# A change to a kernel

A Trainium2 kernel in raw Bass. Each change is traced through the code before it is run; then its result is given, and at the end why.

## The inputs

From the reference program:

~~~python
D_MODEL = 1024
BATCH = 1
SEQ = 1024
DEPTH = 1
DEC_BATCH = 8
DEC_SEQ = 16
PAST_LEN = 256
CHUNK = 64
N_META = 16
Q_BLOCK = 128
RWKV_HEAD_DIM = 64
RWKV_WIDTH = D_MODEL // 2
RWKV_HEADS = RWKV_WIDTH // RWKV_HEAD_DIM
DECAY_LORA = 64
AAA_LORA = 64
GATE_LORA = 128
DECAY_SCALE = 0.6065306597126334
V_HEAD = 64
MLA_WIDTH = D_MODEL - RWKV_WIDTH
MLA_HEADS = MLA_WIDTH // V_HEAD
Q_LORA = 384
KV_LORA = 256
QK_NOPE = 64
QK_ROPE = 32
ATTN_SCALE = (QK_NOPE + QK_ROPE) ** -0.5
ROPE_THETA = 10000.0
MIX_WIDTH = RWKV_WIDTH + MLA_WIDTH
C_RWKV = 3 * RWKV_WIDTH + DECAY_LORA + AAA_LORA + GATE_LORA
C_MLA = Q_LORA + KV_LORA + QK_ROPE
C_IN = C_RWKV + C_MLA
D_FF = 4 * D_MODEL
LN_EPS = 1e-5
RMS_EPS = 1e-6
GN_EPS = 64e-5
DEEPNORM_ALPHA = (2.0 * DEPTH) ** 0.25
DEEPNORM_BETA = (8.0 * DEPTH) ** -0.25
NEG_INF = -1e30
kernel_name = 'hymba_rwkv7_mla_streaming_encoder_step'
~~~

The reference program's inputs, by name, type and shape:

~~~text
x_prompt: float32 [1, 1024, 1024]
x_sample: float32 [8, 16, 1024]
cache_mla_latent: float32 [1, 8, 256, 256]
cache_mla_rope: float32 [1, 8, 256, 32]
state_rwkv: float32 [1, 8, 8, 64, 64]
state_shift: float32 [1, 8, 1, 1792]
meta_tokens: float32 [16, 1024]
ln_in_g: float32 [1024]
ln_in_b: float32 [1024]
w_in: float32 [1, 1024, 2464]
mu_shift: float32 [1, 1792]
w_decay_up: float32 [1, 64, 512]
decay_base: float32 [1, 512]
w_aaa_up: float32 [1, 64, 512]
aaa_base: float32 [1, 512]
w_gate_up: float32 [1, 128, 512]
k_k: float32 [1, 512]
k_a: float32 [1, 512]
r_k: float32 [1, 512]
gn_g: float32 [1, 512]
gn_b: float32 [1, 512]
q_norm_g: float32 [1, 384]
w_qb: float32 [1, 384, 768]
kv_norm_g: float32 [1, 256]
w_kvb: float32 [1, 256, 1024]
mla_out_g: float32 [1, 512]
w_out: float32 [1, 1024, 1024]
ln1_g: float32 [1, 1024]
ln1_b: float32 [1, 1024]
w_up: float32 [1, 1024, 4096]
w_down: float32 [1, 4096, 1024]
ln2_g: float32 [1, 1024]
ln2_b: float32 [1, 1024]
~~~

## The kernel

This version passes the check below. Parts that the changes do not touch are left out, as marked.

~~~python
from contextlib import ExitStack
import numpy as np
import concourse.bass as bass
from concourse import mybir
F32 = mybir.dt.float32
F32R = mybir.dt.float32r
I32 = mybir.dt.int32
ALU = mybir.AluOpType
ACT = mybir.ActivationFunctionType
X = mybir.AxisListType.X
P = 128
D = 1024
# ... lines 13 to 88 left out
def phase_project(nc, io, M):
    with ExitStack() as ctx:
# ... lines 91 to 98 left out
        stats, mean, rstd, tmp = sb("a_st", [P, 2, 12]), sb("a_mv", [P, 2, 2]), sb("a_rs", [P, 2]), sb("a_t", [P, 2])
# ... lines 100 to 238 left out
        def _(dve):
# ... lines 240 to 244 left out
            def moments(batch):
                w0, w1 = batch
                for w in range(w0, w1):
# ... lines 248 to 251 left out
                    step(dve.bn_aggr(mean[0:n, t, 0:2], stats[0:n, t, 0:12]))
            def scales(batch):
                w0, w1 = batch
                n, m = max(tokens(w)[1] for w in range(w0, w1)), w1 - w0
                step(dve.tensor_scalar(mean[0:n, 0:m, 1], mean[0:n, 0:m, 1], LN_EPS, None, ALU.add))
                rsqrt(dve, step, rstd[0:n, 0:m], mean[0:n, 0:m, 1], tmp[0:n, 0:m])
            def norm(w, t):
# ... lines 259 to 261 left out
                step(dve.scalar_tensor_tensor(h[0:n, :], h[0:n, :], mean[0:n, t, 0:1], g_row[0:n, :],
# ... lines 263 to 275 left out
            norm(0, 0)
# ... lines 277 to 281 left out
            norm(1, 0)
            for batch in BATCHES[2:]:
# ... lines 284 to 287 left out
                norm(w0, 0)
                norm(w0 + 1, 1)
# ... lines 290 to 354 left out
def phase_mlp(nc, io):
    with ExitStack() as ctx:
# ... lines 357 to 372 left out
        mean, rstd = sb("c_mv", [P, BLK, 2]), sb("c_rs", [P, BLK])
# ... lines 374 to 382 left out
        LATE = 4
# ... lines 384 to 471 left out
        def _(pool):
# ... lines 473 to 480 left out
            def shift(T, kind):
# ... lines 482 to 495 left out
            for T in range(N_TILE - BLK):
                scale(T, "h1")
                shift(T, "h1")
            for b in range(N_BLK):
                first, kind = (N_TILE - BLK, "h1") if b == 0 else (BLK * (b - 1), "y")
                for f in range(NF):
                    square(NF * b + f)
                    if 5 <= f < 5 + 2 * BLK:
# ... lines 504 to 506 left out
                        else:
                            shift(T, kind)
# ... lines 509 to 580 left out
        def _(dve):
# ... lines 582 to 617 left out
            def moments(T, kind):
# ... lines 619 to 622 left out
                step(dve.bn_aggr(mean[:, t, 0:2], stats[:, t, 0:12]))
            def scales(t0, t1):
                step(dve.tensor_scalar(mean[:, t0:t1, 1], mean[:, t0:t1, 1], LN_EPS, None, ALU.add))
                rsqrt(dve, step, rstd[:, t0:t1], mean[:, t0:t1, 1], tmp[:, t0:t1])
            def normalise(T, kind):
                t = T % BLK
                dve.tensor_scalar(of(T), of(T), mean[:, t, 0:1], rstd[:, t:t + 1], ALU.subtract, ALU.mult)\
# ... lines 630 to 634 left out
            def beside(b, f):
# ... lines 636 to 665 left out
            for U in range(N_UNIT):
                b, f = divmod(U, NF)
                first = turned(BLK * (b + 1), True)[0]
                if f < NF - 1:
# ... lines 670 to 673 left out
                    if f <= 2 * BLK:
                        beside(b, f)
# ... lines 676 to 685 left out
            def finish(T):
                t, x = T % BLK, of(T)
                step(dve.scalar_tensor_tensor(x, x, mean[:, t, 0:1], rows["ln2_g"][:, :], ALU.subtract, ALU.mult))
# ... lines 689 to 696 left out
            finish(T)
# ... lines 698 to 701 left out
            finish(T + 1)
            finish(T + 2)
# ... lines 704 to 830 left out
                    for U in range(e - LATE, e):
                        pe.wait_ge(S("relu"), U - 1)
                        up(b, U, U % 2)
                        if U == e - LATE:
                            down(U - 1, (U - 1) % 2)
                    for t in range(BLK):
                        for U in range(e - LATE, e):
                            if t == 0:
                                down_wait(U)
                            last = down_part(t, slot_of(U), final=U == e - 1)
                            if t == BLK - 1:
                                last.then_inc(S("row_used"), 1)
CHUNK = 64
HALF = -0.5 * DECAY
LEVELS = {META: 3, P: 5}
N_CONST = 6
C_LOWER, C_UPPER, C_UPPER_EQ, C_IDENT, C_UPPER_16, C_EQ_TWICE = range(N_CONST)
C_PAIR = C_LOWER
def heads(ap, width=HD):
    return ap.rearrange("p (h d) -> p h d", d=width)
class Jobs:
    def __init__(self, S, banks, tag):
        self.S, self.banks, self.tag, self.number = S, banks, tag, {}
    def fill(self, pe, name):
        q = len(self.number)
        assert name not in self.number, name
        self.number[name] = q
        if q >= len(self.banks):
            pe.wait_ge(self.S(f"{self.tag}_taken{q % len(self.banks)}"), q // len(self.banks))
        return self.banks[q % len(self.banks)]
    def filled(self, last):
        last.then_inc(self.S(f"{self.tag}_filled"), 1)
    def take(self, eng, name):
        eng.wait_ge(self.S(f"{self.tag}_filled"), self.number[name] + 1)
        return self.banks[self.number[name] % len(self.banks)]
    def taken(self, last, name):
        last.then_inc(self.S(f"{self.tag}_taken{self.number[name] % len(self.banks)}"), 1)
        return self.S(f"{self.tag}_taken{self.number[name] % len(self.banks)}"), self.number[name] // len(self.banks) + 1
    def wait_filled(self, eng, name):
        eng.wait_ge(self.S(f"{self.tag}_filled"), self.number[name] + 1)
    def wait_taken(self, eng, name):
        q = self.number[name]
        eng.wait_ge(self.S(f"{self.tag}_taken{q % len(self.banks)}"), q // len(self.banks) + 1)
ROWS_EARLY = (("k_k", W), ("k_a", W), ("r_k", W), ("gn_g", W), ("gn_b", W), ("kv_norm_g", KV_LORA), ("mla_out_g", W))
def mix_weights(sb):
    M = {
        "const": sb("m_const", [P, N_CONST, P]),
        "cvec": sb("m_cvec", [P, 8]),
        "ind": sb("m_ind", [P, 10]),
        "wdec": sb("m_wdec", [LORA + 1, W]),
        "waaa": sb("m_waaa", [LORA + 1, W]),
        "wgate": sb("m_wgate", [P, W]),
        "w_qb": sb("m_wqb", [P, Q_LORA // P, HEADS * QH]),
        "w_kvb": sb("m_wkvb", [P, 2, HEADS * 2 * HD]),
        "mu": sb("m_mu", [P, C_RWKV]),
        "ring": sb("m_ring", [P, 6, D]), "pr0": sb("m_pr0", [P, C_IN]), "pr": sb("m_pr", [P, C_IN]),
    }
    M["mixed"] = M["ring"][:, 4, :]
    for r, width in ROWS_EARLY:
        M[r] = sb(f"m_{r}", [P, width])
    return M
def mix_weights_late(sb):
    M = {n: sb(f"m_{n}", [P, W]) for n in ("a", "kt", "gate", "bonus", "gate0", "bonus0", "zr", "SA")}
    M.update({
        "q_norm_g": sb("m_q_norm_g", [P, Q_LORA]), "prev": sb("m_prev", [P, 4 * W]),
        "table": sb("m_table", [P, 2 * ROPE]), "wl": sb("m_wl", [P, PAIRS, DEC_B]), "upper_eq_16": sb("m_upper_eq_16", [P, P]),
        "c": sb("m_c", [P, KV_LORA]), "kr": sb("m_kr", [P, ROPE]), "qn": sb("m_qn", [P, Q_LORA]),
    })
    return M
def mix_loads(io, M):
    return [
        (M["const"][:, :, :], io["const"].rearrange("m p n -> p m n")),
        (M["cvec"][:, :], io["cvec"]), (M["ind"][:, :], io["ind"]),
        (M["wdec"][0:LORA, :], io["w_decay_up"][0]), (M["wdec"][LORA:LORA + 1, :], io["decay_base"]),
        (M["waaa"][0:LORA, :], io["w_aaa_up"][0]), (M["waaa"][LORA:LORA + 1, :], io["aaa_base"]),
        (M["wgate"][:, :], io["w_gate_up"][0]),
        (M["w_qb"][:, :, :], io["w_qb"][0].rearrange("(k p) n -> p k n", p=P)),
        (M["w_kvb"][:, :, :], io["w_kvb"][0].rearrange("(k p) n -> p k n", p=P)),
        (M["mu"][:, :], bcast(io["mu_shift"][0])),
    ] + [(M[r][:, :], bcast(io[r][0])) for r, _ in ROWS_EARLY]
# ... lines 911 to 923 stand in the diff
    steps += [("turn_sides", 0, None), ("turn", 0, None)]
    for i in range(count):
        beside = [[(s, i - 1, None) for s in (norm[m] if i > 1 else [])]
# ... lines 927 to 937 stand in the diff
            late = [step for step in beside[v] if step[0] in LATE[vector]]
# ... lines 939 to 944 stand in the diff
            steps += [("scan_z", i, c)] + attend("weights", v) + [("scan_sa", i, c)] + pair(v)
            steps += attend("score", v + 1) + [("scan_s", i, c)]
            if c == 0:
                steps += [step for piece in beside[levels:] for step in piece]
            v += 1
        steps += [("merge_meta", i, None)] * (i > 0)
        steps += [("turn_sides", i + 1, None)] * (i + 1 < count)
        steps += [("merge_out", i, None)] * (i > 0)
        steps += [("turn", i + 1, None)] * (i + 1 < count)
        steps += [("merge_turn", i, None)] * (i > 0)
    return [(s, i, v) for s, i, v in steps if i >= EARLY or s not in ("shift_diff", "shift")]
def phase_mix_prompt(nc, io, M):
    with ExitStack() as ctx:
        def sb(name, shape, dt=F32):
            return ctx.enter_context(nc.sbuf_tensor(name, shape, dt))
        def psum(name, shape):
            return ctx.enter_context(nc.psum_tensor(name, shape, F32))
        S = Semaphores(nc, io["semaphores"], "b_")
        pr = [M["pr0"], M["pr"]]
        prev = M["prev"]
        w_inc, w_inv, w_ex, kk = (prev[:, W * m:W * m + W] for m in range(4))
        table = M["table"]
        laT, lgT = sb("b_laT", [LORA + 1, 2, P]), sb("b_lgT", [P, P])
        td, tmp = sb("b_td", [P, W]), sb("b_tmp", [P, W])
        la, lg = tmp[:, 0:LORA], tmp[:, LORA:LORA + P]
        a_, kt_ = ([sb(f"b_{n}0", [P, W]), M[n]] for n in ("a", "kt"))
        gate_, bonus_ = ([M[f"{n}0"], M[n]] for n in ("gate", "bonus"))
        wl_ = [sb(f"b_wl{i}", [P, PAIRS, 2]) for i in range(2)]
        KT, RT = sb("b_KT", [P, PAIRS, P]), sb("b_RT", [P, PAIRS, P])
        khBT = M["ring"][:, 5, :]
        khT, BT = (khBT[:, W * m:W * m + W].rearrange("p (k n) -> p k n", k=PAIRS) for m in range(2))
        q = khBT[:, 0:HEADS * QH].rearrange("p (h d) -> p h d", d=QH)
        qt = khBT[:, HEADS * QH:HEADS * (QH + ROPE)].rearrange("p (h d) -> p h d", d=ROPE)
        BTn = td[:, :].rearrange("p (k n) -> p k n", k=PAIRS)
        IA, XA, F = (sb(f"b_{n}", [P, HEADS, CHUNK]) for n in ("IA", "XA", "F"))
        XC, QP = (sb(f"b_{n}", [P, 2, HEADS, CHUNK]) for n in ("XC", "QP"))
        X0, CM, QM, PM = XC[:, 0], XC[:, 1], QP[:, 0], QP[:, 1]
        zr, SA = M["zr"], M["SA"]
        state = sb("b_state", [P, PAIRS, HD])
        mixed = M["mixed"]
        ssq = sb("b_ssq", [P, 4])
        qn, c, kr, krt = M["qn"], M["c"], M["kr"], sb("b_krt", [P, ROPE])
        cT = sb("b_cT", [P, 2, P])
        qT = sb("b_qT", [QH + 1, HEADS, P])
        kTall = sb("b_kT", [QH + 1, HEADS, PROMPT])
        vall, vmeta, vbd = sb("b_v", [P, SEQ // P, W]), mixed[0:META, 0:W], sb("b_vbd", [P, W])
        Pb = [M["ring"][:, i, :] for i in range(2)]
        PTb = [M["ring"][:, 2 + i, :].rearrange("p (k n) -> p k n", n=P) for i in range(2)]
        OT = sb("b_OT", [P, PAIRS, P])
        qnT = sb("b_qnT", [P, 3, P])
        sm, pm = sb("b_sm", [P, HEADS, META]), sb("b_pm", [P, HEADS, META])
        pmT = sm[:, :, :].rearrange("p h m -> p (h m)")
        SC = psum("b_SC", [P, SEQ])
        O = psum("b_O", [P, PAIRS, P])
        ZY = psum("b_ZY", [P, 1024]).rearrange("p (g x k d) -> p g x k d", g=2, x=2, k=PAIRS)
        Z, Y = ZY[:, :, 0], ZY[:, :, 1]
        J = Jobs(S, [psum(f"b_R{i}", [P, 512]) for i in range(3)], "b")
        ident = M["const"][:, C_IDENT, :]
        upper, upper_eq = (M["const"][:, m, :] for m in (C_UPPER, C_UPPER_EQ))
        low_c, up_c = (M["const"][:, C_PAIR, CHUNK * m:CHUNK * m + CHUNK] for m in range(2))
        eq_c, twice_c = (M["const"][:, C_EQ_TWICE, CHUNK * m:CHUNK * m + CHUNK] for m in range(2))
        NP = len(TILES) - 1
        stat = sb("b_stat", [P, 80])
        n2, rk, t8, bs, mu8, v8, rs8, mm, rs, rsm = (stat[:, 8 * m:8 * m + 8] for m in range(10))
        mxc, nb = sb("b_mx", [P, 8]), sb("b_nb", [P, 8])
        ms, rs2, t2 = sb("b_ms", [P, 4]), sb("b_rs2", [P, 4]), sb("b_t2", [P, 4])
        den = sb("b_den", [P, 8])
        block = ctx.enter_context(nc.Block())
        def bc(ap8, n):
            return ap8[0:n, :].unsqueeze(2).to_broadcast([n, HEADS, HD])
        def rows_of(n, c):
            return slice(CHUNK * c, CHUNK * c + min(n, CHUNK))
        def by_pair(row):
            return row.rearrange("p (k g d) -> p g k d", k=PAIRS, g=2)
        def four(bank, n, rows=None):
            return bank[0:(n if rows is None else rows), 0:4 * n].rearrange("p (k n) -> p k n", k=4)
        def chunk_no(i, c_):
            return 0 if i == 0 else 2 * i - 1 + c_
        def wait_shifted(eng, i):
            if i >= EARLY:
# ... lines 1025 to 1031 left out
        def _(pe):
# ... lines 1033 to 1067 left out
            for step, i, v in schedule():
# ... lines 1069 to 1076 left out
                if step == "turn_latent":
# ... lines 1078 to 1087 left out
                if step == "turn_lora":
# ... lines 1089 to 1115 left out
                if step == "latent_keys":
# ... lines 1117 to 1126 left out
                if step == "latent_rest":
# ... lines 1128 to 1283 left out
                    pe.wait_ge(S("ot_out"), i)
                    turns("OT", lambda b: [(b[:, P * k:P * k + P], OT[:, k, :]) for k in range(PAIRS)])
        @block.sync
        def _(sp):
            def load(i):
                t0, n = TILES[i]
                if i >= EARLY:
                    sp.wait_ge(S("state_ready"), chunk_no(i - 1, 0) + 1)
                    sp.wait_ge(S("bonus_ready"), i - 1)
                    sp.dma_start(pr[i % 2][0:n, :], io["p"][1 + t0:1 + t0 + n, :]).then_inc(S(f"pr_landed{i % 2}"), 16)
                    for name in ("KT", "RT", "khT", "BT"):
                        if (i - 1, name) in J.number:
                            J.wait_filled(sp, (i - 1, name))
                if i:
                    sp.wait_ge(S("kr_ready"), i)
                    if i >= 2:
                        sp.wait_ge(S("q_ready"), i - 1)
                if i == NP:
                    sp.wait_ge(S("shift_copied"), 16 * len(shifts))
                if i >= EARLY:
                    sp.dma_start(prev[0:n, 0:C_RWKV], io["p"][t0:t0 + n, 0:C_RWKV] if i < NP else io["prev"])\
                      .then_inc(S("prev_landed"), 16)
                sp.dma_start(table[0:n, :], io["table"][t0:t0 + n, :]).then_inc(S("table_landed"), 16)
            def store_mix(i):
                t0, n = TILES[i]
                sp.wait_ge(S("rw_out"), i)
                sp.wait_ge(S("at_out"), i)
                sp.dma_start(io["mix"][t0 - META:t0 - META + n, :], mixed[:, :]).then_inc(S("mix_stored"), 16)
            load(0)
            sp.dma_start(M["q_norm_g"][:, :], bcast(io["q_norm_g"][0])).then_inc(S("q_norm_landed"), 16)
            rows = io["p"][1 + PROMPT:1 + TOKENS, 0:C_RWKV].rearrange("(b t) c -> b t c", b=DEC_B)
            before = io["prev"].rearrange("(b t) c -> b t c", b=DEC_B)
            shifts = [(before[:, 1:DEC_T, :], rows[:, 0:DEC_T - 1, :]), (before[:, 0, :], io["state_shift"][0, :, 0, :]),
                      (io["o_shift_s"][0, :, 0, :], rows[:, DEC_T - 1, :]),
                      (io["o_shift_p"][0, 0], io["p"][PROMPT:PROMPT + 1, 0:C_RWKV])]
            for i in range(NP):
                t0, n = TILES[i]
                sp.wait_ge(S("c_ready"), i + 1)
                sp.dma_start(io["o_lat_p"][0, 0, t0:t0 + n, :], c[0:n, :]).then_inc(S("c_stored"), 16)
                sp.wait_ge(S("kr_ready"), i + 1)
                sp.dma_start(io["o_rope_p"][0, 0, t0:t0 + n, :], kr[0:n, :]).then_inc(S("kr_stored"), 16)
                load(i + 1)
                if i == 0:
                    sp.wait_ge(S("vbd_zero"), 1)
                    J.wait_taken(sp, (0, "v"))
                    for h in range(HEADS):
                        sp.dma_start(vbd[META * h:META * h + META, HD * h:HD * h + HD], vmeta[:, HD * h:HD * h + HD])\
                          .then_inc(S("vbd_ready"), 16)
                if i >= 2:
                    store_mix(i - 1)
                if i == 2:
                    for dst, src in shifts:
                        sp.dma_start(dst, src).then_inc(S("shift_copied"), 16)
                if i == 3:
                    sp.dma_start(M["upper_eq_16"][:, :], io["masks"][1]).then_inc(S("masks_landed"), 16)
            sp.wait_ge(S("state_ready"), chunk_no(NP - 1, 1) + 2)
            sp.dma_start(io["o_state_p"].rearrange("(g p) v -> p g v", p=P), state[:, :, :]).then_inc(S("state_stored"), 16)
            sp.wait_ge(S("state_stored"), 16)
            sp.wait_ge(S("c_stored"), 16 * NP)
            sp.wait_ge(S("kr_stored"), 16 * NP)
            sp.wait_ge(S("mix_stored"), 16 * (NP - 2))
            sp.wait_ge(S("shift_copied"), 16 * len(shifts))
            sp.wait_ge(S("masks_landed"), 16)
        @block.gpsimd
        def _(pool):
            step = Steps(pool, S("pool_step"))
            for s, i, v in schedule():
                t0, n = TILES[i]
                p_ = pr[i % 2]
                r_, k_, v_ = (p_[0:n, W * m:W * m + W] for m in range(3))
                a, kt, gate, bonus, wl = a_[i % 2], kt_[i % 2], gate_[i % 2], bonus_[i % 2], wl_[i % 2]
                if s == "shift_diff":
                    pool.wait_ge(S("sh_diff"), i + 1 - EARLY)
                    pool.tensor_tensor(prev[0:n, 0:C_RWKV], prev[0:n, 0:C_RWKV], M["mu"][0:n, :], ALU.mult).then_inc(S("sh_mu"), 1)
                if s == "turn" and i:
                    pool.wait_ge(S("q_ready"), i)
                    if i >= 2:
                        pool.wait_ge(S("scored"), HEADS * (i - 1))
                        past = kTall[QH:QH + 1, :, t0 + CHUNK - P:t0]
                        pool.memset(past, 0.0).then_inc(S("past_set"), 1)
# ... lines 1364 to 1370 stand in the diff
                        pool.wait_ge(S("kr_stored"), 16 * i)
                        J.wait_taken(pool, (i - 1, "cT"))
                    x = p_[0:n, C_IN - ROPE:C_IN]
                    cos, sin = table[0:n, 0:ROPE], table[0:n, ROPE:2 * ROPE]
                    step(pool.tensor_tensor(krt[0:n, 0:16], x[:, 16:32], sin[:, 0:16], ALU.mult))
                    step(pool.tensor_tensor(krt[0:n, 16:32], x[:, 0:16], sin[:, 16:32], ALU.mult))
                    step(pool.tensor_tensor(kr[0:n, :], x, cos, ALU.mult))
                    pool.tensor_tensor(kr[0:n, :], kr[0:n, :], krt[0:n, :], ALU.add).then_inc(S("kr_ready"), 1)
                if s == "lora_up" and i == 0:
                    pool.memset(vbd[:, :], 0.0).then_inc(S("vbd_zero"), 1)
                    pool.wait_ge(S("vbd_zero"), 1)
                    pool.memset(kTall[QH:QH + 1, :, :], 0.0).then_inc(S("later_clear"), 1)
                    pool.wait_ge(S("later_clear"), 1)
                if s == "lora_up":
                    J.wait_taken(pool, (i, "aaa"))
                    pool.tensor_scalar(a[0:n, :], a[0:n, :], 0.5, 0.5, ALU.mult, ALU.add).then_inc(S("a_ready"), 1)
                if s == "key_squares":
                    wait_shifted(pool, i)
                    if i == 1:
                        pool.wait_ge(S("KT_src"), 1)
                        pool.wait_ge(S("b_ready"), 1)
                    pool.tensor_tensor(kk[0:n, :], k_, M["k_k"][0:n, :], ALU.mult).then_inc(S("kk0_ready"), 1)
                if s == "keys":
                    pool.wait_ge(S("kt_ready"), i + 1)
                    if i >= 3:
                        pool.wait_ge(S("rw_out"), i - 2)
                    step(pool.tensor_tensor(bonus[0:n, :], r_, kt[0:n, :], ALU.mult))
                    pool.tensor_tensor(bonus[0:n, :], bonus[0:n, :], M["r_k"][0:n, :], ALU.mult).then_inc(S("rb_ready"), 1)
                if s == "products":
                    pool.wait_ge(S("kk_ready"), i + 1)
                    pool.tensor_tensor(a[0:n, :], kk[0:n, :], a[0:n, :], ALU.mult).then_inc(S("b_ready"), 1)
                    pool.wait_ge(S("bs_ready"), i + 1)
                    step(pool.tensor_tensor(heads(bonus[0:n, :]), heads(v_), bc(bs, n), ALU.mult))
                    pool.tensor_tensor(bonus[0:n, :], bonus[0:n, :], M["gn_b"][0:n, :], ALU.add).then_inc(S("bonus_ready"), 1)
                if s == "latent_rest" and i:
                    J.wait_taken(pool, (i, "q", 0))
                    J.wait_taken(pool, (i, "q", 1))
                    cos = table[:, 0:ROPE].unsqueeze(1).to_broadcast([P, HEADS, ROPE])
                    sa = table[:, ROPE:ROPE + 16].unsqueeze(1).to_broadcast([P, HEADS, 16])
                    sb_ = table[:, ROPE + 16:2 * ROPE].unsqueeze(1).to_broadcast([P, HEADS, 16])
                    step(pool.tensor_tensor(qt[:, :, 0:16], q[:, :, NOPE + 16:QH], sa, ALU.mult))
                    step(pool.tensor_tensor(qt[:, :, 16:32], q[:, :, NOPE:NOPE + 16], sb_, ALU.mult))
                    step(pool.tensor_tensor(q[:, :, NOPE:QH], q[:, :, NOPE:QH], cos, ALU.mult))
                    pool.tensor_tensor(q[:, :, NOPE:QH], q[:, :, NOPE:QH], qt, ALU.add).then_inc(S("q_ready"), 1)
                if s == "variance":
                    pool.wait_ge(S("yn_ready"), i)
# ... lines 1417 to 1423 stand in the diff
                if s == "squares":
                    wait_rows(act, i)
                    if i:
                        act.wait_ge(S("sq_read"), i)
                        act.wait_ge(S("kk_ready"), i)
                    for m, (c0, width) in enumerate(((C_RWKV, Q_LORA), (C_RWKV + Q_LORA, KV_LORA))):
                        act.activation(tmp[0:n, 0:width], p_[0:n, c0:c0 + width], ACT.Square,
                                       accum_out=ssq[0:n, m:m + 1]).then_inc(S("ssq_ready"), 1)
                        act.wait_ge(S("ssq_ready"), 2 * i + m + 1)
                if s == "turn_latent":
                    bank = J.take(act, (i, "cT"))
                    act.activation(cT[:, :, 0:n], bank[:, 0:2 * n].rearrange("p (k n) -> p k n", k=2), ACT.Copy)\
                       .then_inc(S("cT_out"), 1)
                    src = bank[NOPE:QH, 2 * n:3 * n].unsqueeze(1).to_broadcast([ROPE, HEADS, n])
                    J.taken(act.activation(kTall[NOPE:QH, :, t0:t0 + n], src, ACT.Copy), (i, "cT"))
                    if i:
                        bank = J.take(act, (i, "qnT"))
                        J.taken(act.activation(qnT[:, :, :], bank[:, 0:3 * n].rearrange("p (k n) -> p k n", k=3),
                                               ACT.Copy), (i, "qnT"))
                        J.wait_taken(act, (i, "cT"))
                if s == "lora":
                    wait_shifted(act, i)
                    act.activation(la[0:n, :], p_[0:n, 3 * W:3 * W + LORA], ACT.Tanh).then_inc(S("la_ready"), 1)
                    act.activation(lg[0:n, :], p_[0:n, 3 * W + 2 * LORA:C_RWKV], ACT.Tanh, scale=0.5)\
                       .then_inc(S("lg_tanh"), 1)
                    act.wait_ge(S("lg_tanh"), i + 1)
                    act.activation(lg[0:n, :], lg[0:n, :], ACT.Copy, scale=0.5, bias=0.5).then_inc(S("la_ready"), 1)
                if s == "turn_lora":
                    bank = J.take(act, (i, "loraT"))
                    act.activation(laT[0:LORA, :, 0:n], bank[0:LORA, 0:2 * n].rearrange("p (k n) -> p k n", k=2),
                                   ACT.Copy).then_inc(S("laT_out"), 1)
                    J.taken(act.activation(lgT[:, 0:n], bank[:, 2 * n:3 * n], ACT.Copy), (i, "loraT"))
                if s == "lora_up":
                    if i:
                        J.wait_filled(act, (i - 1, "XC", 1))
                    if i >= 2:
                        act.wait_ge(S("state_ready"), chunk_no(i - 1, 0) + 1)
                    if i >= 3:
                        act.wait_ge(S("rw_out"), i - 2)
                    for name, dst in (("dec", td), ("aaa", a)):
                        bank = J.take(act, (i, name))
                        J.taken(act.activation(dst[0:n, :], bank[0:n, :], ACT.Tanh, scale=0.5), (i, name))
                    bank = J.take(act, (i, "gate"))
                    J.taken(act.activation(gate[0:n, :], bank[0:n, :], ACT.Copy), (i, "gate"))
                if s == "decay":
                    if i == 1:
                        J.wait_filled(act, (0, "KT"))
                        act.wait_ge(S("BT_src"), 1)
                    bank = J.take(act, (i, "inc"))
                    inc, inv, ex, col = (0, 1, 2, 4 if i == 0 else 3) if i < NP else (5, 6, 7, 4)
                    act.activation(w_inc[0:n, :], bank[0:n, :], ACT.Exp, scale=HALF, bias=M["cvec"][0:n, inc:inc + 1])\
                       .then_inc(S("winc_ready"), 1)
                    J.taken(act.activation(w_inv[0:n, :], bank[0:n, :], ACT.Exp, scale=-HALF,
                                           bias=M["cvec"][0:n, inv:inv + 1]), (i, "inc"))
                    bank = J.take(act, (i, "ex"))
                    J.taken(act.activation(w_ex[0:n, :], bank[0:n, :], ACT.Exp, scale=HALF,
                                           bias=M["cvec"][0:n, ex:ex + 1]), (i, "ex"))
                    bank = J.take(act, (i, "total"))
                    to, m = (wl, 2) if i < NP else (M["wl"], DEC_B)
                    J.taken(act.activation(to[:, :, :], bank[:, 0:PAIRS * m].rearrange("p (g c) -> p g c", g=PAIRS), ACT.Exp,
                                           scale=HALF, bias=M["cvec"][:, col:col + 1]), (i, "total"))
                if s == "key_squares":
                    act.wait_ge(S("kk0_ready"), i + 1)
                    act.activation(tmp[0:n, :], kk[0:n, :], ACT.Square).then_inc(S("kksq_ready"), 1)
                if s == "latent_rest":
                    bank = J.take(act, (i, "v"))
                    dst = vall[:, i - 1, :] if i else vmeta
                    J.taken(act.activation(dst, bank[0:n, :], ACT.Copy), (i, "v"))
                    if i:
                        for g in range(2):
                            bank = J.take(act, (i, "q", g))
                            J.taken(act.activation(q[:, 4 * g:4 * g + 4, :],
                                                   bank[:, 0:4 * QH].rearrange("p (h d) -> p h d", d=QH), ACT.Copy),
                                    (i, "q", g))
                if s == "turn_sides":
                    bank = J.take(act, (i, "KT"))
                    J.taken(act.activation(KT[:, :, 0:n], four(bank, n, P), ACT.Copy), (i, "KT"))
                if s == "turn":
                    bank = J.take(act, (i, "BT"))
                    act.activation(BT[:, :, 0:n], four(bank, n, P), ACT.Copy).then_inc(S("BTp_out"), 1)
# ... lines 1504 to 1518 left out
                if s == "mean":
# ... lines 1520 to 1553 left out
                if s == "finish":
# ... lines 1555 to 1560 left out
        def _(dve):
            step = Steps(dve, S("dve_step"))
            dve.memset(laT[LORA:LORA + 1, :, :], 1.0).then_inc(S("ones_set"), 1)
            for s, i, v in schedule(vector=True):
# ... lines 1565 to 1568 left out
                if s == "shift_diff":
# ... lines 1570 to 1573 left out
                if s == "shift":
# ... lines 1575 to 1578 left out
                if s == "norm":
# ... lines 1580 to 1596 left out
                if s == "keys":
# ... lines 1598 to 1601 left out
                if s == "key_norm":
# ... lines 1603 to 1607 left out
                if s == "products":
# ... lines 1609 to 1621 left out
                if s == "latent_keys" and i == 0:
# ... lines 1623 to 1631 left out
                if s == "latent_keys":
# ... lines 1633 to 1692 left out
                if s == "mean":
# ... lines 1694 to 1698 left out
                if s == "variance":
# ... lines 1700 to 1704 left out
                if s == "gate_out":
# ... lines 1706 to 1734 left out
                if s == "finish":
# ... lines 1736 to 1744 left out
def sample_steps(engine):
    def plain(*names):
        return [(n, None) for n in names]
    def request(v, beside=()):
        return [("score", v + 2), ("weights", v + 1), ("context", v)] + plain(*beside)
    if engine == "tensor":
        steps = plain("turn_latent", "turn_a", "queries", "turn_b", "gram_x", "turn_queries", "gram_q")
        steps += [("newton_t", 0), ("absorb", 0), ("newton_x", 0)] + plain("own_z") + [("absorb", 1), ("newton_t", 1)]
        steps += plain("own_y") + [("absorb", 2), ("newton_x", 1), ("absorb", 3), ("newton_t", 2), ("score", 0)]
        steps += [("newton_x", 2), ("score", 1)] + plain("pick") + [("weights", 0)]
        steps += request(0, ["pick_turn"]) + request(1, ["scan_sa"]) + request(2, ["scan_y"])
        steps += request(3) + request(4) + request(5) + [("update", 0)]
        return steps + [("weights", 7), ("context", 6), ("context", 7), ("update", 1), ("values", None)]
    if engine == "vector":
        steps = plain("mean_8", "init", "turn_a", "variance_8", "gate_out_8", "turn_b", "gram_x", "turn_queries", "gram_q")
        steps += [("newton_t", 0), ("newton_t", 1), ("newton_t", 2), ("score", 0), ("weights", 0), ("score", 1), ("weights", 1)]
        steps += [("score", 2), ("weights", 2), ("score", 3), ("weights", 3)] + plain("scan_sa")
        steps += [("score", 4)] + plain("scan_y") + [("weights", 4), ("score", 5), ("weights", 5)] + plain("mean")
        steps += [("score", 6), ("weights", 6)] + plain("variance") + [("score", 7), ("weights", 7), ("update", 0)]
        return steps + plain("gate_out") + [("update", 1), ("values", None)]
    steps = plain("turn_latent", "squares_8", "turn_a", "queries", "turn_b", "turn_queries")
    steps += [("absorb", 0), ("newton_x", 0), ("absorb", 1), ("absorb", 2), ("newton_x", 1), ("absorb", 3), ("score", 0)]
    steps += [("newton_x", 2), ("score", 1)] + plain("pick") + [("weights", 0)]
    steps += [("score", 2), ("weights", 1), ("context", 0)] + plain("pick_turn")
    for v in range(1, DEC_B - 2):
        steps += [("weights", v + 1)] + plain("mean") * (v == 4) + [("score", v + 2), ("context", v)]
    return steps + [("weights", 7), ("context", 6), ("context", 7), ("values", None)]
def phase_mix_sample(nc, io, M):
    with ExitStack() as ctx:
# ... lines 1774 to 1835 left out
        def squares(bank, x=0, n=HEADS):
# ... lines 1837 to 1843 left out
        def _(pe):
# ... lines 1845 to 1849 left out
            for step, v in sample_steps("tensor"):
                if step == "turn_latent":
# ... lines 1852 to 2076 left out
        def _(act):
            for s, v in sample_steps("scalar"):
# ... lines 2079 to 2084 left out
                if s == "turn_latent":
# ... lines 2086 to 2123 left out
                if s == "newton_x":
                    bank = J.take(act, ("X", v))
                    J.taken(act.activation(XA[:, :, :], squares(bank), ACT.Copy), ("X", v))
# ... lines 2127 to 2143 left out
                if s == "mean":
# ... lines 2145 to 2155 left out
        def _(dve):
            step = Steps(dve, S("dve_step"))
            for s, v in sample_steps("vector"):
# ... lines 2159 to 2192 left out
                if s == "gram_x":
                    for g in range(2):
                        bank = J.take(dve, ("XC", g))
                        half = lambda m: m[:, g:HEADS:2, :]
                        dve.copy_predicated(half(IA), sides(low_s.bitcast(I32), PAIRS), squares(bank, 0, PAIRS))
                        dve.copy_predicated(half(X0), sides(up_s.bitcast(I32), PAIRS), squares(bank, 1, PAIRS))
                        J.taken(dve.tensor_tensor(half(CM), squares(bank, 2, PAIRS), sides(up_s, PAIRS), ALU.mult), ("XC", g))
                if s == "gram_q":
                    for g in range(2):
                        bank = J.take(dve, ("QP", g))
                        half = lambda m: m[:, g:HEADS:2, :]
                        dve.tensor_tensor(half(QM), squares(bank, 0, PAIRS), sides(eq_s, PAIRS), ALU.mult)
                        J.taken(dve.tensor_tensor(half(PT), squares(bank, 1, PAIRS), sides(eq_s, PAIRS), ALU.mult), ("QP", g))
                if s == "newton_t":
                    bank = J.take(dve, ("T", v))
                    J.taken(dve.scalar_tensor_tensor(F[:, :, :], squares(bank), -1.0, sides(twice_s, HEADS),
# ... lines 2209 to 2233 left out
                if s == "mean":
# ... lines 2235 to 2238 left out
                if s == "variance":
# ... lines 2240 to 2245 left out
                if s == "gate_out":
# ... lines 2247 to 2339 left out
~~~

## The check

Each version is built for the chip and then run in the instruction-level simulator with its race detector on. The run must end, and the outputs must be finite and agree with the reference within bounds. A version can fail by a data race, a semaphore race, a deadlock, NaN or inf, wrong values, a read of memory that it has not written, or a refusal by the build. The simulator fills memory that was never written with NaN and refuses most reads of bytes that still belong to an earlier tile. The race detector takes semaphore waits and drains, with what follows from them, as order. Queue order serves between TensorE's matmuls and transposes, except in the row-tile case below; on another engine it does not order a compute instruction's write after an earlier compute instruction's read, whatever the distance. It also counts as data races, when nothing orders them, two engines on one PSUM bank and 32-partition quadrant, reads included; two matmuls from different row tiles of one tiling mode into one bank and quadrant; and two Pool instructions in which different Q7 cores both read or both write the same 16 partitions, the cores being counted from each operand's start partition. A wait on an engine's compute instruction covers its earlier compute instructions. Most reads of SBUF or PSUM bytes last written under another tensor's name are refused, padding included.

## Change 1, to the kernel above

~~~diff
--- before.py
+++ after.py
@@ -911,13 +911,15 @@
 SAMPLE_AHEAD = ("shift", "norm", "lora", "turn_lora", "key_squares", "key_norm", "lora_up", "decay", "keys", "products")
 LATE = {True: ("mean", "keys", "latent_keys"),
         False: ("shift", "norm", "turn_latent", "lora", "turn_lora", "key_squares", "key_norm", "keys", "latent_keys",
-                "products", "latent_rest", "mean", "variance", "gate_out", "finish")}
-def schedule(vector=False):
-    prepare = [["shift", "norm"], ["turn_latent", "lora"], ["turn_lora", "key_squares"],
+                "products", "latent_rest", "variance", "gate_out", "finish")}
+def schedule(vector=False, scalar=False):
+    prepare = [["shift", "norm"], ["turn_latent"], ["lora", "turn_lora", "key_squares"],
                ["key_norm", "lora_up"], ["decay", "keys", "latent_keys"], ["products", "latent_rest"]]
     if vector:
-        prepare = [[], ["shift", "norm"], [], [], ["key_norm", "keys", "latent_keys"], ["products", "latent_rest"]]
-    norm = [[], ["mean"], ["variance"], ["gate_out"], [], ["finish"]]
+        prepare = [[], ["norm"], ["shift"], [], ["key_norm", "keys", "latent_keys"], ["products", "latent_rest"]]
+    norm = [[], [], ["mean"], ["variance"], ["gate_out"], ["finish"]]
+    if vector:
+        norm = [[], ["mean"], ["variance"], ["gate_out"], [], ["finish"]]
     count = len(TILES) - 1
     ahead = lambda piece, i: [] if i > count else [(s, i, None) for s in piece if i < count or s in SAMPLE_AHEAD]
     steps = [("shift_diff", 0, None), ("squares", 0, None)] + [(s, 0, None) for piece in prepare for s in piece]
@@ -927,11 +929,12 @@
                   + ahead(prepare[m], i + 1) for m in range(len(prepare))]
         if vector:
             beside[0] = [("shift_diff", i + 1, None)] + beside[0]
+            beside[2].reverse()
         attend = lambda name, v: [(name, i, v)] if i and v < HEADS else []
         pair = lambda v: [("values", i, v // 2)] if i and v % 2 and v < HEADS else []
         outputs = [[], [("through", i, None)], [], [], []] if i else [[("through", i, None)]] + [[]] * 4
         steps += attend("score", 0) + [("grams", i, None)]
-        steps += [("shift_diff", i + 1, None), ("squares", i + 1, None)] * (not vector)
+        steps += [("squares", i + 1, None), ("shift_diff", i + 1, None)] * (not vector)
         steps += attend("weights", 0) + attend("score", 1)
         levels = LEVELS[TILES[i][1]]
         for v in range(levels):
@@ -939,6 +942,9 @@
             steps += [("newton_t", i, v)] + [("grams_q", i, None)] * (i > 0 and v == 0)
             steps += [step for step in beside[v] if step not in late]
             steps += attend("weights", v + 1) + [("newton_x", i, v)] + pair(v + 1)
+            if scalar:
+                steps += [step for step in late if step[0] in ("lora", "turn_lora")]
+                late = [step for step in late if step[0] not in ("lora", "turn_lora")]
             steps += attend("score", v + 2) + outputs[v] + late
         v = levels + 1
         for c in range(1 if i == 0 else 2):
@@ -1364,7 +1370,7 @@
                         pool.wait_ge(S("past_set"), i - 1)
                     pool.memset(kTall[QH:QH + 1, :, t0 + CHUNK:t0 + P], 1.0).then_inc(S("later_set"), 1)
                     pool.wait_ge(S("later_set"), i)
-                if s == "norm":
+                if s == "squares":
                     pool.wait_ge(S("table_landed"), 16 * (i + 1))
                     wait_rows(pool, i)
                     if i:
@@ -1417,7 +1423,7 @@
                     pool.tensor_tensor(zr[:, :], zr[:, :], M["gn_g"][:, :], ALU.mult).then_inc(S("yg_ready"), 1)
         @block.scalar
         def _(act):
-            for s, i, v in schedule():
+            for s, i, v in schedule(scalar=True):
                 t0, n = TILES[i]
                 p_ = pr[i % 2]
                 a, kt, gate, bonus, wl = a_[i % 2], kt_[i % 2], gate_[i % 2], bonus_[i % 2], wl_[i % 2]
~~~

### Trace

1. Hunks in order.
 - `LATE[False]` loses "mean". `schedule` gains `scalar`.
 - Non-vector `prepare`: "lora" moves from piece 1 to piece 2.
 - Vector `prepare`: `["shift","norm"]` becomes "norm" in piece 1 and "shift" in piece 2.
 - Non-vector `norm`: mean, variance and gate_out each move one piece later. The vector list keeps its places.
 - `beside[2].reverse()` for the vector queue.
 - ("squares", i+1) now precedes ("shift_diff", i+1) for non-vector queues.
 - Scalar queue: "lora" and "turn_lora" go before `attend("score", v + 2)`.
 - Pool: the rope key block (`krt`, `kr`, `table`, `kr_ready`) moves from "norm" to "squares".
 - Act uses `schedule(scalar=True)`.
 No shape, bank or allocation changes.

2. Is each step still emitted once per tile? The non-vector pieces still hold all twelve preparation names. The vector list holds norm, shift, key_norm, keys, latent_keys, products and latent_rest, as before. For i = 0, `levels` is 3 (`LEVELS[META]`) and `beside[3:]` comes out at c == 0; for i ≥ 1, five levels run and `beside[5]` comes out there. The scalar filter removes from `late` only what it appends. "squares" exists for tile 0 and for i+1 = 1..9, the tiles "norm" served, so `kr_ready` still ends at NP + 1. Counts hold.

3. Can the Pool block on the earlier key? In iteration i it runs for tile i+1 and waits `table_landed` ≥ 16(i+2), `kr_stored` ≥ 16(i+1) and the taking of (i,"cT"). The sync queue at index i waits `c_ready` ≥ i+1, stores c, waits `kr_ready` ≥ i+1, stores kr, then runs `load(i + 1)`.
 First trip, i = 0: `kr_ready` ≥ 1 comes from squares(0) in the prologue; c(0) comes from the prologue norm. The table load precedes the vbd DMAs, so `vbd_zero` is not in its way.
 Middle, i = 4: `load(5)` waits `state_ready` ≥ chunk_no(4,0)+1 = 8. The final wait for 18 over 17 chunks suggests one initial increment, so 8 means chunks 0..6, through tile 3. `bonus_ready` ≥ 4 covers tiles 0..3; `q_ready` ≥ 4 is latent_rest(4), iteration 3; KT, RT, khT and BT of tile 4 are transposed at the end of iteration 3. The preceding `store_mix(2)` needs tile 2's outputs, whose finish is in iteration 3.
 Last, i = 8: `load(9)` also waits for shift copies issued at index 2. Nothing printed needs this new Pool position first, so the cycle suspected here is absent.

4. Is the earlier key a race? `x` is `p_[0:n, C_IN - ROPE:C_IN]`, behind `wait_rows(pool, i)`, which moved along with the code. `load` replaces `table` only after `kr_ready` ≥ i and `q_ready` ≥ i-1, so both readers of the old table are covered. `kr` is rewritten after its store completed and after (i-1,"cT") was taken, which follows the PE's read. `krt` is rewritten after `kr_stored`, whose DMA waited for the old final add. The internal `step` waits remain. The GPSIMD reference of the Trainium skill warns about Q7 cores reading each other's partitions; all operands here start at partition 0, so each core keeps its own rows. Closed.

5. Does the squares/shift_diff swap matter? Pool does the key first, then waits `sh_diff` and multiplies `prev`. Vector emits shift_diff(i+1) at level 0 and needs `sh_mu` only in shift, now at level 2. The key needs no shift. Act's squares still waits `sq_read` and `kk_ready`. No cycle.

6. Vector: norm before shift. Norm concerns latent columns from C_RWKV, as act's squares shows; shift serves rows read as r, k, v and lora, columns below C_RWKV. Level 1 emits norm after newton_t(1) and mean late. PE's turn_latent is late at level 1, so c is produced in time. Level 2 is `[variance] + [shift]` reversed: shift, then variance. Pool key_squares and act lora use `wait_shifted`, so moving shift cannot expose old rows.

7. Pool variance moves from level 2 to level 3, behind key_squares(i+1). Key_squares waits for shift, which Vector issues before variance. Pool variance waits `yn_ready` from Vector level 2. Vector gate_out at level 3 can wait for `yg_ready`; Pool reaches it without needing gate_out, because only key_squares stands between. Had variance stayed ahead of shift on Vector, the chain would still be acyclic but slower.

8. Act lora before score: at level 2 act does mean, weights(3), newton_x(2), lora, turn_lora, score(4), key_squares. PE does newton_x(2), score(4), turn_lora. Would PE score(4) need act score(4) first? It can need act score(3) to free SC, and that is emitted at level 1. PE turn_lora needs `la_ready`, which act lora gives before taking. PE weights(4), the consumer of act score(4), is at level 3. In the `Jobs` ring of three banks, act takes X(2) before loraT, matching PE fill order. At i = 0 attention is absent. No cycle appears.

9. The overlay `la, lg = tmp[...]`: squares writes `tmp`, then waits `ssq_ready`; lora writes; turn_lora's take proves the transposes have read it; key_squares writes afterwards. The scalar list keeps lora, turn_lora, key_squares in that order, so this write-after-read stays ordered.

10. Act mean now follows turn_latent(i+1) and newton_t(2), where it used to lead turn_latent at level 1. PE emits through(i) at level 1 before turn_latent. If through waited on act mean, PE would wait on act mean, act on the latent bank, and that bank on PE: a cycle. The bodies of act mean, Vector mean and through are left out. Vector mean stays at level 1; a Y release there would leave through unaffected. Printed lines do not establish a dependence on act mean.

11. Act mean against Vector variance: act reaches mean at level 2 before weights(3), and what precedes it is PE's turn_latent and level-1 work. Vector variance may wait for act mean, but act mean precedes anything fed by later Vector steps; Vector mean precedes both. The scratch of act mean is also left out; its order before lora is unchanged.

12. Weighing: no printed wait becomes unreachable and no printed buffer loses its guard. The riskiest new access is the early rewrite of `kr`, closed by `pool.wait_ge(S("kr_stored"), 16 * i)` and `J.wait_taken(pool, (i - 1, "cT"))`. The remaining risk is a hang through the unseen through/mean relation. The forecast is a pass.

Verdict before the run: it passes the check (chance of passing: 75 in 100).

### Result

The version deadlocked.

~~~text
DeadlockException: Deadlock detected!
simulate(): machine quiescent with 11 timeline(s) still parked — deadlock:
  Core 0: ACT waits for DVE, DVE waits for PL, PL waits for ACT.
  The program has branches, so an instruction said to be still to come may never run.
  Core 0: ACT is stuck at I-9309 (EventSemaphore, just before kernel.py:1471): b_rw_out (Sem147) is 0 and must be >= 1. DVE I-10740 (TensorTensor, kernel.py:1720) would add 1, but comes 3 instructions after I-10735, where DVE is stuck; 6 more instructions would add to it.
  Core 0: DVE is stuck at I-10735 (EventSemaphore, just before kernel.py:1714): b_yg_ready (Sem164) is 0 and must be >= 1. PL I-8740 (TensorTensor, kernel.py:1423) would add 1, but comes 1 instruction after I-8738, where PL is stuck; 6 more instructions would add to it.
  Core 0: PL is stuck at I-8738 (TensorScalarPtr, kernel.py:1392): b_b_taken2 (Sem108) is 37 and must be >= 38. ACT I-9312 (Activation, kernel.py:1471) would add 1, but comes 2 instructions after I-9309, where ACT is stuck; 113 more instructions would add to it.
  Core 0: PE is stuck at I-4049 (Matmult, kernel.py:1081): b_b_taken1 (Sem105) is 37 and must be >= 38. ACT I-9310 (Activation, kerne
~~~

## Trying a fix

Three queues wait in a ring in iteration 2. ACT, in lora_up(3), waits b_rw_out >= 1 (i - 2). DVE would raise it in gate_out(1), but waits b_yg_ready >= 1, raised by Pool variance(1). Pool has not reached that: it stands in lora_up(3), where J.wait_taken(pool, (i, "aaa")) wants b_b_taken2 >= 38 from that same ACT step. The PE line, cut off, is a further waiter on a bank. The change put variance into piece 3, beside lora_up. LATE[False] holds variance but not lora_up, so lora_up is emitted first. Step 7 counted only key_squares in between. Variance must precede lora_up; making it early in its new piece does that without returning it to piece 2. Pool keys, the other printed rw_out waiter, comes a level later.

~~~diff
--- before.py
+++ after.py
@@ -912,5 +912,5 @@
 LATE = {True: ("mean", "keys", "latent_keys"),
         False: ("shift", "norm", "turn_latent", "lora", "turn_lora", "key_squares", "key_norm", "keys", "latent_keys",
-                "products", "latent_rest", "variance", "gate_out", "finish")}
+                "products", "latent_rest", "gate_out", "finish")}
 def schedule(vector=False, scalar=False):
     prepare = [["shift", "norm"], ["turn_latent"], ["lora", "turn_lora", "key_squares"],
~~~

Level 3 on Pool becomes variance(i-1), then lora_up(i+1). Variance needs yn_ready, which Vector likely gives at level 2, before gate_out; so yg_ready, rw_out and the bank follow in turn. The piece stays where the change put it, and each step is still emitted once, so counts hold. Remaining risk: a race or a later hang that this ring hid, chiefly around the earlier key or the later Act mean, whose body is left out. Chance of passing: 77 in 100.

The patched version passed the check.

The run confirms that the cycle is gone and that no second fault appears in the simulator; a chip was not tried. The patch cures the fault and gives up Pool's late slot for variance. Piece 2, where variance stood before change 1, also precedes lora_up; that placement was not run with the rest of the change. One correction: Pool keys is not "the other printed rw_out waiter": `store_mix` also has `sp.wait_ge(S("rw_out"), i)`. That Vector gives `yn_ready` at level 2 was a guess at left-out lines.

## Why change 1 failed

The deciding rule comes from the code and the message: each queue runs in program order, so a queue cannot reach a signal that stands behind its own wait, and waits that lead back to that signal close a cycle. Before change 1, variance stood in piece 2, so Pool had issued it before it came to lora_up in piece 3. A chip would hang too.

The trace in hindsight. Step 7 went wrong: "Pool reaches it without needing gate_out, because only key_squares stands between". It followed variance from level 2 to level 3 without expanding level 3 into its early and late parts. The printed `prepare`, `norm` and `LATE[False]` were enough to do so. Its closing claim that "the chain would still be acyclic" falls with it, since the order of shift and variance on Vector does not remove the cycle through lora_up. The step itself had already assumed that gate_out waits for `yg_ready`; no step examined lora_up's waits.

Step 12's "no printed wait becomes unreachable" is therefore false. Step 10 looked for a cycle through turn_latent and mean instead. The patched version keeps that placement and did not deadlock, so that suspicion did not come true in the simulator.

Step 2 also miscounts: the non-vector pieces hold thirteen preparation names, not twelve. Its conclusion that each step is still emitted once per tile is unaffected.

To carry over. When a schedule change moves a step to another level, write out each queue's early and late order there. For every step now ahead of the moved one, here lora_up(i+1) ahead of variance(i-1), check whether its waits lead back to what the moved step signals. For a step moved earlier, check in the same way whether its own waits lead back to a signal of a step now behind it.
